# Shorter tail of the last expert pass: accumulator banks split by pick parity, finer last batches, split final norm and store

A Trainium2 kernel in raw Bass, reviewed for correctness before it was run.

## The reference

~~~python
import jax, jax.numpy as jnp
from jax import lax
import numpy as np
D_MODEL = 1024
BATCH = 1
SEQ = 256
DEPTH = 2
A_HEADS = 8
A_HEAD_DIM = 64
A_LATENT = 128
IDX_HEADS = 8
IDX_DIM = 32
TOPK_MAX = 256
Q_BLOCK = 128
R_HEADS = 4
R_DK = 128
R_DV = 128
R_CHUNK = 128
CONV_WIDTH = 31
P_HEADS = 8
P_NKEYS = 128
P_EXPERTS = P_NKEYS * P_NKEYS
P_QDIM = 256
P_TOPK = 16
P_TOKEN_BLOCK = 128
EPS = 1e-6
IN_SIZES = (A_HEADS * A_HEAD_DIM,
            A_LATENT,
            IDX_HEADS * IDX_DIM,
            IDX_DIM,
            IDX_HEADS,
            R_HEADS * R_DK,
            R_HEADS * R_DK,
            R_HEADS * R_DV,
            R_HEADS * R_DV)
W_IN_COLS = sum(IN_SIZES)
MIX_WIDTH = A_HEADS * A_HEAD_DIM + R_HEADS * R_DV
kernel_name = 'hybrid_dsa_retention_conformer_peer'
def rms_norm(x, g):
    xf = x.astype(jnp.float32)
    y = xf * lax.rsqrt(jnp.mean(xf * xf, axis=-1, keepdims=True) + EPS)
    return (y * g.astype(jnp.float32)).astype(x.dtype)
def layer_norm(x, g, b):
    xf = x.astype(jnp.float32)
    mu = jnp.mean(xf, axis=-1, keepdims=True)
    var = jnp.mean(jnp.square(xf - mu), axis=-1, keepdims=True)
    y = (xf - mu) * lax.rsqrt(var + EPS)
    return (y * g.astype(jnp.float32) + b.astype(jnp.float32)).astype(x.dtype)
def dsa_sparse_attention(q_a, c_kv, q_idx, k_idx, w_idx, w_uk, w_uv):
    B, L, _ = q_a.shape
    topk = min(TOPK_MAX, L // 4)
    n_blk = L // Q_BLOCK
    q_a = q_a.reshape(B, L, A_HEADS, A_HEAD_DIM)
    q_lat = jnp.einsum('bshd,hcd->bshc', q_a, w_uk)
    q_idx = q_idx.reshape(B, L, IDX_HEADS, IDX_DIM)
    w_idx = w_idx * (IDX_HEADS ** -0.5)
    to_blocks = lambda t: t.reshape((B, n_blk, Q_BLOCK) + t.shape[2:]).swapaxes(0, 1)
    key_pos = jnp.arange(L)
    scale = A_HEAD_DIM ** -0.5
    def block(args):
        ql, qi, wi, blk = args
        q_pos = blk * Q_BLOCK + jnp.arange(Q_BLOCK)
        rel = jax.nn.relu(jnp.einsum('bqhd,bsd->bqhs', qi, k_idx))
        score = jnp.einsum('bqhs,bqh->bqs', rel, wi)
        causal = key_pos[None, :] <= q_pos[:, None]
        score = jnp.where(causal[None], score, -jnp.inf)
        _, idx = lax.top_k(score, topk)
        valid = idx <= q_pos[None, :, None]
        c_sel = jax.vmap(lambda c, i: c[i])(c_kv, idx)
        logits = jnp.einsum('bqhc,bqkc->bqhk', ql, c_sel).astype(jnp.float32) * scale
        logits = jnp.where(valid[:, :, None, :], logits, -jnp.inf)
        p = jax.nn.softmax(logits, axis=-1).astype(c_sel.dtype)
        return jnp.einsum('bqhk,bqkc->bqhc', p, c_sel)
    o_lat = lax.map(block, (to_blocks(q_lat), to_blocks(q_idx), to_blocks(w_idx),
                            jnp.arange(n_blk)))
    o_lat = o_lat.swapaxes(0, 1).reshape(B, L, A_HEADS, A_LATENT)
    out = jnp.einsum('bshc,hcd->bshd', o_lat, w_uv)
    return out.reshape(B, L, A_HEADS * A_HEAD_DIM)
def rotary(x):
    L, d = x.shape[1], x.shape[-1]
    inv_freq = 1.0 / (10000.0 ** jnp.linspace(0.0, 1.0, d // 2, dtype=jnp.float32))
    ang = jnp.arange(L, dtype=jnp.float32)[:, None] * inv_freq[None, :]
    cos = jnp.cos(ang)[None, :, None, :]
    sin = jnp.sin(ang)[None, :, None, :]
    x1 = x[..., 0::2]
    x2 = x[..., 1::2]
    return jnp.stack([x1 * cos - x2 * sin, x1 * sin + x2 * cos], axis=-1).reshape(x.shape)
def chunkwise_retention(q, k, v):
    B, L, _ = q.shape
    C = R_CHUNK
    N = L // C
    f32 = jnp.float32
    q = rotary(q.astype(f32).reshape(B, L, R_HEADS, R_DK))
    k = rotary(k.astype(f32).reshape(B, L, R_HEADS, R_DK)) * (R_DK ** -0.5)
    v = v.astype(f32).reshape(B, L, R_HEADS, R_DV)
    log_g = jnp.log1p(-jnp.exp2(-5.0 - jnp.arange(R_HEADS, dtype=f32)))
    pos = jnp.arange(C, dtype=f32)
    diff = pos[:, None] - pos[None, :]
    decay = jnp.where(diff >= 0, jnp.exp(jnp.maximum(diff, 0.0)[None] * log_g[:, None, None]), 0.0)
    xi = jnp.exp((pos + 1.0)[None, :] * log_g[:, None])
    zeta = jnp.exp((C - 1.0 - pos)[None, :] * log_g[:, None])
    g_chunk = jnp.exp(C * log_g)
    chunks = lambda t: t.reshape(B, N, C, R_HEADS, t.shape[-1]).transpose(1, 0, 3, 2, 4)
    qc, kc, vc = chunks(q), chunks(k), chunks(v)
    inner = jnp.einsum('nbhce,nbhse->nbhcs', qc, kc) * decay
    inner = jnp.einsum('nbhcs,nbhse->nbhce', inner, vc)
    def step(state, inp):
        qn, kn, vn = inp
        cross = jnp.einsum('bhcd,bhde->bhce', qn, state) * xi[None, :, :, None]
        state = state * g_chunk[None, :, None, None] + jnp.einsum(
            'bhcd,bhce->bhde', kn * zeta[None, :, :, None], vn)
        return state, cross
    state0 = jnp.zeros((B, R_HEADS, R_DK, R_DV), f32)
    _, cross = lax.scan(step, state0, (qc, kc, vc))
    out = (inner + cross).transpose(1, 0, 3, 2, 4).reshape(B, L, R_HEADS, R_DV)
    mu = jnp.mean(out, axis=-1, keepdims=True)
    var = jnp.mean(jnp.square(out - mu), axis=-1, keepdims=True)
    return (out - mu) * lax.rsqrt(var + EPS)
def attention_retention_mixer(h, w_in, kv_norm, w_uk, w_uv, w_o):
    B, L, _ = h.shape
    proj = h @ w_in
    points = np.cumsum(IN_SIZES)[:-1].tolist()
    qa, ckv, qi, ki, wi, rq, rk, rv, rg = jnp.split(proj, points, axis=-1)
    ckv = rms_norm(ckv, kv_norm)
    a_out = dsa_sparse_attention(qa, ckv, qi, ki, wi, w_uk, w_uv)
    ret = chunkwise_retention(rq, rk, rv).reshape(B, L, R_HEADS * R_DV).astype(h.dtype)
    b_out = jax.nn.silu(rg) * ret
    return jnp.concatenate([a_out, b_out], axis=-1) @ w_o
def conformer_conv_module(h, w_pw1, b_pw1, w_dw, b_dw, ln_g, ln_b, w_pw2, b_pw2):
    D = h.shape[-1]
    a = h @ w_pw1 + b_pw1
    a = a[..., :D] * jax.nn.sigmoid(a[..., D:])
    y = lax.conv_general_dilated(a, w_dw[:, None, :], window_strides=(1,),
                                 padding=((CONV_WIDTH - 1, 0),),
                                 dimension_numbers=('NWC', 'WIO', 'NWC'),
                                 feature_group_count=D) + b_dw
    y = jax.nn.silu(layer_norm(y, ln_g, ln_b))
    return y @ w_pw2 + b_pw2
def peer_ffn(h, w_q, sub_keys, u, v):
    B, L, D = h.shape
    T = B * L
    xf = h.reshape(T, D)
    q = (xf @ w_q).reshape(T, P_HEADS, 2, P_QDIM // 2)
    s1 = jnp.einsum('thd,kd->thk', q[:, :, 0], sub_keys[0])
    s2 = jnp.einsum('thd,kd->thk', q[:, :, 1], sub_keys[1])
    v1, i1 = lax.top_k(s1, P_TOPK)
    v2, i2 = lax.top_k(s2, P_TOPK)
    cand = (v1[..., :, None] + v2[..., None, :]).reshape(T, P_HEADS, P_TOPK * P_TOPK)
    sv, ci = lax.top_k(cand, P_TOPK)
    e1 = jnp.take_along_axis(i1, ci // P_TOPK, axis=-1)
    e2 = jnp.take_along_axis(i2, ci % P_TOPK, axis=-1)
    eidx = (e1 * P_NKEYS + e2).reshape(T, P_HEADS * P_TOPK)
    gate = jax.nn.softmax(sv.astype(jnp.float32), axis=-1).astype(h.dtype).reshape(T, P_HEADS * P_TOPK)
    n_blk = T // P_TOKEN_BLOCK
    def block(args):
        xb, ib, gb = args
        hb = jnp.einsum('td,tkd->tk', xb, u[ib])
        act = jax.nn.gelu(hb, approximate=False) * gb
        return jnp.einsum('tk,tkd->td', act, v[ib])
    out = lax.map(block, (xf.reshape(n_blk, P_TOKEN_BLOCK, D),
                          eidx.reshape(n_blk, P_TOKEN_BLOCK, -1),
                          gate.reshape(n_blk, P_TOKEN_BLOCK, -1)))
    return out.reshape(B, L, D)
def setup_inputs(seed: int = 0) -> dict:
    key = jax.random.key(seed)
    ks = iter(jax.random.split(key, 32))
    n_even = (DEPTH + 1) // 2
    n_odd = DEPTH // 2
    D = D_MODEL
    def nrm(shape, scale):
        return jax.random.normal(next(ks), shape, jnp.float32) * scale
    def gain(shape):
        return 1.0 + nrm(shape, 0.01)
    return {
        'x': nrm((BATCH, SEQ, D), 1.0),
        'mix_norm_e': gain((n_even, D)),
        'w_in': nrm((n_even, D, W_IN_COLS), D ** -0.5),
        'kv_norm': gain((n_even, A_LATENT)),
        'w_uk': nrm((n_even, A_HEADS, A_LATENT, A_HEAD_DIM), A_HEAD_DIM ** -0.5),
        'w_uv': nrm((n_even, A_HEADS, A_LATENT, A_HEAD_DIM), A_LATENT ** -0.5),
        'w_o': nrm((n_even, MIX_WIDTH, D), MIX_WIDTH ** -0.5),
        'mix_norm_o': gain((n_odd, D)),
        'conv_w1': nrm((n_odd, D, 2 * D), D ** -0.5),
        'conv_b1': nrm((n_odd, 2 * D), 0.01),
        'conv_dw': nrm((n_odd, CONV_WIDTH, D), CONV_WIDTH ** -0.5),
        'conv_dw_b': nrm((n_odd, D), 0.01),
        'conv_ln_g': gain((n_odd, D)),
        'conv_ln_b': nrm((n_odd, D), 0.01),
        'conv_w2': nrm((n_odd, D, D), D ** -0.5),
        'conv_b2': nrm((n_odd, D), 0.01),
        'ffn_norm': gain((DEPTH, D)),
        'peer_wq': nrm((DEPTH, D, P_HEADS * P_QDIM), D ** -0.5),
        'peer_keys': nrm((DEPTH, 2, P_NKEYS, P_QDIM // 2), (P_QDIM // 2) ** -0.5),
        'peer_u': nrm((DEPTH, P_EXPERTS, D), D ** -0.5),
        'peer_v': nrm((DEPTH, P_EXPERTS, D), D ** -0.5),
        'final_norm': gain((D,)),
    }
def reference(x, mix_norm_e, w_in, kv_norm, w_uk, w_uv, w_o, mix_norm_o, conv_w1, conv_b1,
              conv_dw, conv_dw_b, conv_ln_g, conv_ln_b, conv_w2, conv_b2, ffn_norm,
              peer_wq, peer_keys, peer_u, peer_v, final_norm):
    for layer in range(DEPTH):
        j = layer // 2
        if layer % 2 == 0:
            h = rms_norm(x, mix_norm_e[j])
            x = x + attention_retention_mixer(h, w_in[j], kv_norm[j], w_uk[j], w_uv[j], w_o[j])
        else:
            h = rms_norm(x, mix_norm_o[j])
            x = x + conformer_conv_module(h, conv_w1[j], conv_b1[j], conv_dw[j], conv_dw_b[j],
                                          conv_ln_g[j], conv_ln_b[j], conv_w2[j], conv_b2[j])
        h = rms_norm(x, ffn_norm[layer])
        x = x + peer_ffn(h, peer_wq[layer], peer_keys[layer], peer_u[layer], peer_v[layer])
    return rms_norm(x, final_norm)
_drawn_inputs = setup_inputs
def setup_inputs(seed=0):
    import zlib
    import numpy as np
    out = dict(_drawn_inputs(seed))
    spreads = {}
    factors = {'kv_norm': 8.0,
     'mix_norm_o': 8.0,
     'conv_b1': 8.0,
     'conv_dw_b': 5.412,
     'conv_ln_g': 8.0,
     'conv_ln_b': 8.0,
     'conv_b2': 7.175,
     'ffn_norm': 8.0,
     'peer_wq': 3.087,
     'peer_keys': 3.084,
     'peer_u': 3.387,
     'peer_v': 3.053,
     'final_norm': 5.512}
    for name, (base, spread) in spreads.items():
        noise = np.random.default_rng([zlib.crc32(name.encode()), seed]).standard_normal(out[name].shape)
        drawn = base * np.exp(spread * noise) if base else spread * noise
        out[name] = __import__('jax').numpy.asarray(drawn.astype(out[name].dtype))
    for name, factor in factors.items():
        out[name] = (out[name] * factor).astype(out[name].dtype)
    return out
~~~

## The kernel before

This version passed the check below.

Parts that the change does not touch are left out, as marked.

~~~python
import concourse.bass as bass
from concourse import mybir
from contextlib import ExitStack
import numpy as np
P = 128
D = 1024
KD = D // P
TILES = 2
SEQ = TILES * P
LAYERS = 2
A_HEADS, A_DIM, LATENT = 8, 64, 128
I_HEADS, I_DIM = 8, 32
TOPK = SEQ // 4
R_HEADS, R_D = 4, 128
TAPS = 31
HIST = TAPS - 1
P_HEADS, P_TOP = 8, 16
PICKS = P_HEADS * P_TOP
EPS = 1e-6
C_QA = 0
C_CKV = C_QA + A_HEADS * A_DIM
C_QI = C_CKV + LATENT
C_KI = C_QI + I_HEADS * I_DIM
C_WI = C_KI + I_DIM
C_RQ = C_WI + I_HEADS
C_RK = C_RQ + R_HEADS * R_D
C_RV = C_RK + R_HEADS * R_D
C_RG = C_RV + R_HEADS * R_D
C_END = C_RG + R_HEADS * R_D
W_PARTS = [(C_CKV, C_RQ), (C_QA, C_CKV), (C_RQ, C_RK), (C_RK, C_RV), (C_RV, C_RG), (C_RG, C_END)]
RING = 16
AHEAD = 5
BATCH = 4
HALF = P // 2
COLS = D // 2
WCOLS = 256
WBUF = 2
MASKED = -(2.0 ** 126)
TAKEN = -(2.0 ** 127)
OFF = -1e30
LOWEST = -3e38
NORMS = [(0, 0), (0, 1), (1, 0), (1, 1), (2, 0), (3, 0), (2, 1), (3, 1), (4, 0), (4, 1)]
FIN = 8
GAIN_LOADS = [("norm", 0), ("norm", 2), ("norm", 4), ("bias", 0), ("norm", 5), ("norm", 6), ("bias", 1), ("norm", 7), ("norm", 8)]
SAME_GAIN = {1: 0, 3: 2, 9: 8}
X_OF_NORM = [0, 0, 1, 2, 3, 4, 5, 6, 7, 8]
# ... lines 47 to 56 left out
CHUNKS = weight_chunks()
SELECTIONS = [(0, 0), (0, 1), (0, 2), (1, 2), (0, 3), (1, 3), (1, 0), (1, 1)] + [(p, i) for p in (2, 3) for i in range(4)]
def nth_head(p, i, b):
    return 2 * SELECTIONS.index((p, i)) + b + 1
CONV_INS = [(0, 2), (0, 3), (1, 1), (1, 2), (1, 3), (2, 0), (2, 1), (2, 2)]
CONV_GATES = [(0, 3), (1, 0), (1, 2), (1, 3), (2, 0), (2, 1), (2, 2), (2, 3)]
CONV_GLUS = [(1, 1), (1, 5), (1, 13), (2, 1), (2, 5), (2, 9), (2, 13), (3, 1)]
CONV_TAPS = [(1, 6), (1, 9), (1, 12), (1, 15), (2, 2), (2, 5), (2, 7), (2, 10),
             (2, 12), (2, 15), (3, 1), (3, 4), (3, 6), (3, 9), (3, 11), (3, 14)]
CP_DW, CP_BA, CP_BG, CP_DWB, CP_G, CP_B = 0, KD * TAPS, KD * TAPS + KD, KD * TAPS + 2 * KD, KD * TAPS + 3 * KD, KD * TAPS + 4 * KD
CP = CP_B + KD
def hybrid_decoder_trunk_kernel(nc, x, gains, w_in, kv_norm, uk_t, uv_w, w_o, rot, decay,
                                w1, chan, w2, b2, wq, keys_t, experts0, experts1, out):
    f32, u32 = mybir.dt.float32, mybir.dt.uint32
    ALU, ACT, AX = mybir.AluOpType, mybir.ActivationFunctionType, mybir.AxisListType
# ... lines 72 to 75 left out
    with ctx:
        def sb(name, shape, dt=f32):
            return ctx.enter_context(nc.sbuf_tensor(name, shape, dt))
        def sem(name):
            return ctx.enter_context(nc.semaphore(name))
# ... lines 81 to 110 left out
        expo_sum = sb("expo_sum", [P, 2])
        gates = sb("gates", [P, TILES, PICKS])
        eidx = sb("eidx", [P, TILES, PICKS], u32)
        idx_now = sb("idx_now", [P, 2, RING], u32)
        hb = sb("hb", [P, RING])
        ge = sb("ge", [P, RING])
        act_v = sb("act_v", [P, RING])
        diag_all = sb("diag_all", [P, 8 * P])
        diag = diag_all[:, 0:2 * BATCH * HALF].rearrange("p (k c) -> p k c", k=2 * BATCH)
        cand = diag_all[:, 4 * P:8 * P].rearrange("p (h a b) -> p h a b", h=2, a=P_TOP)
        ident2 = sb("ident2", [P, HALF])
        ss = sb("ss", [P, len(NORMS)])
        root = sb("root", [P, len(NORMS)])
        rstd = sb("rstd", [P, len(NORMS)])
        ring_flat = ring[:, :, :].rearrange("p r c -> p (r c)")
        at = [0]
        def in_ring(*dims):
            n = int(np.prod(dims))
            v = ring_flat[:, at[0]:at[0] + n]
            at[0] += n
            names = "abcd"[:len(dims)]
            sizes = {names[i]: dims[i] for i in range(len(dims) - 1)}
            return v if len(dims) == 1 else v.rearrange(f"p ({' '.join(names)}) -> p {' '.join(names)}", **sizes)
        w_part = [in_ring(KD, b - a) for a, b in W_PARTS]
        w_end = at[0]
        at[0] = 0
        rel = [in_ring(I_HEADS * P * (t + 1)) for t in range(TILES)]
        at[0] = 0
        logit, p_t, o_t = [in_ring(A_HEADS * P)], [in_ring(1, A_HEADS * P)], [in_ring(A_HEADS * P)]
# ... lines 140 to 144 left out
        at[0] = KD * (C_RQ - C_CKV)
        ql_t = [h_tok[:, 0, :], in_ring(A_HEADS * P)]
        logit.append(in_ring(A_HEADS * SEQ))
        assert at[0] <= KD * (C_RQ - C_CKV + C_CKV)
# ... lines 149 to 189 left out
        side = ctx.enter_context(nc.psum_tensor("side", [P, 4, 512], f32))
# ... lines 191 to 193 left out
        pm = ctx.enter_context(nc.psum_tensor("pm", [P, 4 * 512], f32))
# ... lines 195 to 217 left out
        w_loaded = [sem(f"w_loaded{i}") for i in range(WBUF)]
        q_ps, q_t_ready, s_ps, s_read, topk_on = sem("q_ps"), sem("q_t_ready"), sem("s_ps"), sem("s_read"), sem("topk_on")
        lead_ready, gate_exp = sem("lead_ready"), sem("gate_exp")
        gathered = [sem(f"gathered{r}") for r in range(RING)]
        idx_copied, may_gather = sem("idx_copied"), sem("may_gather")
        picks_ready = [sem(f"picks_ready{t}") for t in range(TILES)]
        dots_ready, act_ready, diag_ready, v_multiplied = (sem(n) for n in ("dots_ready", "act_ready", "diag_ready", "v_multiplied"))
        pw_ps, sig_ready, glu_ready = sem("pw_ps"), sem("sig_ready"), sem("glu_ready")
        conv_steps, mu_ps, yc_ready, ysq_ready, var_ps, root_ready, u_ready, zsig_ready, z_ready = (
            sem(n) for n in ("conv_steps", "mu_ps", "yc_ready", "ysq_ready", "var_ps", "root_ready", "u_ready", "zsig_ready", "z_ready"))
        w2_ps = sem("w2_ps")
        stored = sem("stored")
        block = ctx.enter_context(nc.Block())
        retention_ps = [side[:, 0:2, :], pm[:, 512:1536].rearrange("p (b c) -> p b c", b=2)]
        retained_ps = [side_flat[:, 1024:1536], pm[:, 1536:2048]]
        b_t_at = [side_flat[:, 0:512], pm[:, 0:512]]
        absorbed_ps = [side[:, 0:2, :], pm[:, 1024:2048].rearrange("p (b c) -> p b c", b=2)]
        logits_at = [side_flat[:, 0:A_HEADS * P], pm[:, 0:A_HEADS * SEQ]]
        p_t_at = [side_flat[:, 1024:2048], pm[:, :]]
        o_at = [side_flat[:, 0:1024], pm[:, 512:1536]]
        a_at = [side_flat[:, 1536:2048], pm[:, 1536:2048]]
        wo_at = [[side_flat[:, c * 512:c * 512 + WCOLS] for c in range(4)], [pm[:, c % 2 * 512:c % 2 * 512 + WCOLS] for c in range(4)]]
        def norm_at(e):
            return side_flat[:, 1024:2048] if e == 2 else pm[:, 1024:2048] if e == 1 else pm[:, 0:1024]
        def head_slot(h):
            return (h % 2) * 2 + h // 2
        PROJ = [("ckv", 0, 0), ("ckv", 1, 0), ("qi", 0, 0), ("ki", 0, 0), ("qi", 1, 0), ("ki", 1, 0), ("qa", 0, 1), ("c_t", 0, 0),
                ("rq", 0, 2), ("rk", 0, 3), ("rv", 0, 4), ("rg", 0, 5),
                ("qa", 1, 1), ("rk", 1, 3), ("rq", 1, 2), ("rv", 1, 4), ("rg", 1, 5)]
        def job_of(kind, i=0):
            return next(n for n, (k, j, _) in enumerate(PROJ) if (k, j) == (kind, i))
        @block.sync
        def _(sp):
            for t in range(TILES):
                sp.dma_start(x_tok[:, t, :], x[t * P:(t + 1) * P, :]).then_inc(x_loaded[t], 16)
                if t == 0:
                    sp.dma_start(gain[:, 0, :], gains[0:1, :].broadcast_to([P, D])).then_inc(gain_loaded[0], 16)
            for i, (a, b) in enumerate(W_PARTS):
                sp.dma_start(w_part[i].rearrange("p k c -> p (k c)"), w_in[:, KD * a:KD * b]).then_inc(w_in_loaded[i], 16)
                if i == 0:
                    sp.dma_start(kvg, kv_norm.broadcast_to([P, LATENT])).then_inc(uk_loaded, 16)
                    sp.dma_start(ukt_sb, uk_t).then_inc(uk_loaded, 16)
                    sp.dma_start(uvw_sb, uv_w).then_inc(uk_loaded, 16)
                    sp.dma_start(rot_sb, rot).then_inc(rot_loaded, 16)
                    sp.dma_start(decay_sb[0], decay[:, :, 0:P]).then_inc(decay_loaded, 16)
            sp.dma_start(keys_sb[:, :, :, :], keys_t).then_inc(small_loaded, 16)
            sp.dma_start(chan_sb[:, :], chan).then_inc(small_loaded, 16)
            def load_gain(kind, e):
                g = GAIN_LOADS.index((kind, e))
                if g >= 2:
                    user, of = GAIN_LOADS[g - 2]
                    of = max([of] + [n for n, first in SAME_GAIN.items() if user == "norm" and first == of])
                    sp.wait_ge(h_ready if user == "norm" else bias_added, of + 1)
                row = gains[NORMS[e][0]:NORMS[e][0] + 1, :] if kind == "norm" else b2
                sp.dma_start(gain[:, g % 2, :], row.broadcast_to([P, D])).then_inc(gain_loaded[g % 2], 16)
            def multiplied(n):
                kind, p, c = CHUNKS[n]
# ... lines 275 to 278 left out
                return (wo_ps if kind == "o" else w2_ps), p * 4 + c + 1
            def load_chunks(kind, p, first, end):
                view = {"o": w_o, "q": wq_l[p // 2], "w1": w1, "w2": w2}[kind]
                for c in range(first, end):
                    n = CHUNKS.index((kind, p, c))
                    if n >= WBUF:
                        sp.wait_ge(*multiplied(n - WBUF))
                    else:
                        sp.wait_ge(ret_s_ready, 1)
                    sp.dma_start(wbuf[:, n % WBUF, :, :].rearrange("p k c -> p (k c)"), view[:, c, :]) \
                      .then_inc(w_loaded[n % WBUF], 16)
            load_gain("norm", 2)
            load_chunks("o", 0, 0, 2)
            sp.wait_ge(ql_ps, 2)
            sp.wait_ge(taken_ready, 2)
            sp.dma_start(decay_sb[1], decay).then_inc(decay_loaded, 16)
            load_chunks("o", 0, 2, 4)
            load_chunks("q", 0, 0, 4)
            load_chunks("o", 1, 0, 4)
            load_chunks("q", 0, 4, 8)
            load_gain("norm", 4)
            load_chunks("q", 1, 0, 4)
            load_gain("bias", 0)
            load_chunks("w1", 0, 0, KD)
            load_gain("norm", 5)
            load_chunks("w2", 0, 0, 4)
            load_chunks("q", 2, 0, 2)
            load_gain("norm", 6)
            load_chunks("q", 2, 2, 6)
            load_gain("bias", 1)
            load_chunks("w1", 1, 0, 2)
            load_chunks("q", 2, 6, 8)
            load_chunks("w1", 1, 2, KD)
            load_gain("norm", 7)
            load_chunks("w2", 1, 0, 4)
            load_chunks("q", 3, 0, 2)
            load_gain("norm", 8)
            load_chunks("q", 3, 2, 8)
            for t in range(TILES):
                sp.wait_ge(h_ready, FIN + t + 1)
                sp.dma_start(out[t * P:(t + 1) * P, :], h_tok[:, t, :]).then_inc(stored, 16)
            sp.wait_ge(stored, 16 * TILES)
        @block.gpsimd
        def _(pool):
            pool.memset(ident[:, :], 1.0)
            pool.memset(mean_w[:, :], 1.0 / D)
            pool.memset(eps[:, :], EPS)
            pool.iota(iota16[:, :], [[1, P_TOP]], base=0, channel_multiplier=0,
                      allow_small_or_imprecise_dtypes=True).then_inc(const_ready, 1)
            pool.wait_ge(const_ready, 1)
            pool.affine_select(out=ident[:, :], in_=ident[:, :], compare_op=ALU.is_equal, fill=0.0, base=0,
                               pattern=[[-1, P]], channel_multiplier=1).then_inc(const_ready, 1)
            pool.wait_ge(const_ready, 2)
            pool.tensor_tensor(ident2[:, :], ident[:, 0:HALF], ident[:, HALF:P], ALU.add).then_inc(const_ready, 1)
            c0 = C_KI - C_CKV
            pool.wait_ge(w_in_loaded[0], 16)
# ... lines 335 to 337 left out
            last.then_inc(ki_copied, 1)
            for t in range(TILES):
                s = P * (t + 1)
                for src, ready, fill, done in ((score, score_ready, MASKED, causal_ready), (mask, taken_ready, OFF, mask_ready)):
                    pool.wait_ge(ready, t + 1)
                    pool.affine_select(out=src[:, t, 0:s], in_=src[:, t, 0:s], compare_op=ALU.is_ge, fill=fill,
                                       base=P * t, pattern=[[-1, s]], channel_multiplier=1).then_inc(done, 1)
            def gathers(p, first, pairs):
                layer, t = p // 2, p % 2
                rounds = PICKS // RING
                with pool.Fori(0, pairs) as i:
                    for half in range(2):
                        r0 = p * rounds + first + half
                        if p != 1:
                            pool.wait_ge(picks_ready[t], i * 2 + (layer * rounds + half + 1))
                        pool.wait_ge(v_multiplied, i * (2 * RING) + (r0 * RING + 1))
                        pool.sem_inc(may_gather, 1)
                        pool.tensor_copy(idx_now[:, half, :], eidx[:, t, ds(i * (2 * RING) + (first + half) * RING, RING)]) \
                            .then_inc(idx_copied, 1)
                        pool.wait_ge(idx_copied, i * 2 + (r0 + 1))
                        for r in range(RING):
                            freed = r0 * RING + r + 1
                            pool.wait_ge(v_multiplied, i * (2 * RING) + freed)
                            if r0 == 0 and r in in_use:
                                if in_use[r]:
# ... lines 363 to 365 left out
                            if r >= AHEAD:
                                pool.wait_ge(gathered[r - AHEAD], i * 32 + 16 * (r0 + 1))
                            elif p or half:
                                pool.wait_ge(gathered[r - AHEAD + RING], i * 32 + 16 * r0)
                            pool.sem_inc(may_gather, 1)
                            pool.indirect_dma_start(ring[:, r, :], None, table[layer],
# ... lines 372 to 382 left out
        def _(act):
            def norm(e):
                t = NORMS[e][1]
                if e < 2:
                    act.wait_ge(x_loaded[t], 16)
                else:
                    act.wait_ge(x_ready, X_OF_NORM[e])
                act.activation(h_tok[:, t, :], x_tok[:, t, :], ACT.Square, accum_out=ss[:, e:e + 1])
                act.drain()
                act.activation(root[:, e:e + 1], ss[:, e:e + 1], ACT.Sqrt, bias=eps[:, :], scale=1.0 / D).then_inc(norm_root, 1)
            def keep_h_t(e, dst):
                act.wait_ge(h_t_ps, e + 1)
# ... lines 395 to 406 left out
            def keep_latents(t):
# ... lines 408 to 413 left out
                act.drain()
                act.activation(c_root[:, t:t + 1], c_ss[:, t:t + 1], ACT.Sqrt, bias=eps[:, :], scale=1.0 / LATENT).then_inc(ckv_root, 1)
            def keep_index(t):
                ps, done = read("qi", t)
# ... lines 418 to 434 left out
            def root_of_group_norm(t):
                g = slice(t * R_HEADS, (t + 1) * R_HEADS)
                act.wait_ge(gn_var, t + 1)
                act.activation(gn_root[:, g], gn_mv[:, g, 1:2].rearrange("p g s -> p (g s)"), ACT.Sqrt, bias=eps[:, :]).then_inc(gn_rooted, 1)
            def keep_retained(t):
                act.wait_ge(b_t_ps, t + 1)
# ... lines 441 to 476 left out
            def keep_input(e):
                keep_h_t(e, hc_t[:, :, :] if e in (3, 4, 6) else h_t[:, :, :])
            def keep_query(p, i, b):
                act.wait_ge(q_ps, nth_head(p, i, b))
                act.copy(q_t[:, b, :], ps_q[:, b, :]).then_inc(q_t_ready, 1)
            def keep_queries(p, i):
                for b in range(2):
                    keep_query(p, i, b)
            def gate_exps(p, i, pair=(0, 1)):
                for b in pair:
                    act.wait_ge(lead_ready, nth_head(p, i, b))
                    act.activation(expo[:, b, :], lead[:, b, :], ACT.Exp, accum_out=expo_sum[:, b:b + 1]).then_inc(gate_exp, 1)
            def expert_round(p, i, between=None):
                t = p % 2
                for b in range(RING // BATCH):
                    n0 = p * PICKS + b * BATCH
                    c = slice(b * BATCH, (b + 1) * BATCH)
                    act.wait_ge(dots_ready, i * RING + (n0 + BATCH))
                    act.activation(ge[:, c], hb[:, c], ACT.Gelu)
                    act.drain()
                    for j in range(BATCH):
                        r = b * BATCH + j
                        last = act.activation(act_v[:, r:r + 1], ge[:, r:r + 1], ACT.Copy,
                                              scale=gates[:, t, ds(i * RING + r, 1)])
                    last.then_inc(act_ready, BATCH)
                    act.drain()
                    act.wait_ge(v_multiplied, i * RING + (RING + n0 - BATCH))
                    for j in range(BATCH):
                        r = b * BATCH + j
                        act.activation(diag[:, (b % 2) * BATCH + j, :], ident2[:, :], ACT.Copy,
                                       scale=act_v[:, r:r + 1]).then_inc(diag_ready, 1)
                    if between:
                        between(b)
                act.drain()
            def gate_of_glu(t, n):
                c = n % 4
                act.wait_ge(pw_ps, t * KD + n + 1)
                act.wait_ge(glu_ready, t * KD + n + 1)
                act.activation(gate_sig[:, c, :], pm[:, c % 2 * 512 + P:c % 2 * 512 + 2 * P], ACT.Sigmoid,
                               bias=chan_sb[:, CP_BG + n:CP_BG + n + 1]).then_inc(sig_ready, 1)
            def conv_square(t):
                act.wait_ge(yc_ready, t + 1)
                act.activation(z_t[:, :, :], y_t[:, :, :], ACT.Square).then_inc(ysq_ready, 1)
            def conv_root(t):
                act.wait_ge(var_ps, t + 1)
                act.activation(rstd_y[:, :], pm[:, P:2 * P], ACT.Sqrt, bias=eps[:, :]).then_inc(root_ready, 1)
            def conv_swish(t):
                act.wait_ge(u_ready, t + 1)
                act.activation(z_t[:, :, :], y_t[:, :, :], ACT.Sigmoid).then_inc(zsig_ready, 1)
            def conv_beside(t, i, b):
                if (i, b) in CONV_GATES:
                    gate_of_glu(t, CONV_GATES.index((i, b)))
                elif (i, b) == (4, 0):
                    conv_square(t)
# ... lines 531 to 581 left out
            root_of_group_norm(1)
            gate_of_retention(1)
            keep_retained(1)
            for i in range(8):
                expert_round(0, i, lambda b: first_beside(i, b))
                if i == 0:
                    gate_exps(0, 1)
            for p in (1, 2, 3):
                for i in range(8):
                    expert_round(p, i, lambda b: beside(p, i, b))
            act.activation(root[:, 9:10], eps[:, :], ACT.Sqrt)
            act.drain()
            norm(9)
        @block.vector
        def _(dve):
            def norm(e):
                t = NORMS[e][1]
                dve.wait_ge(norm_root, e + 1)
                dve.reciprocal(rstd[:, e:e + 1], root[:, e:e + 1])
                dve.drain()
                g = GAIN_LOADS.index(("norm", SAME_GAIN.get(e, e)))
                dve.wait_ge(gain_loaded[g % 2], 16 * (g // 2 + 1))
                dve.scalar_tensor_tensor(out=h_tok[:, t, :], in0=x_tok[:, t, :], scalar=rstd[:, e:e + 1],
                                         in1=gain[:, g % 2, :], op0=ALU.mult, op1=ALU.mult).then_inc(h_ready, 1)
            dve.sem_inc(s_read, 2)
            dve.sem_inc(glu_ready, 2)
            norm(0)
            norm(1)
            dve.wait_ge(uk_loaded, 48)
            for t in range(TILES):
                dve.wait_ge(ckv_root, t + 1)
                dve.reciprocal(c_rstd[:, t:t + 1], c_root[:, t:t + 1])
                dve.drain()
                dve.scalar_tensor_tensor(out=c_tok[:, t, :], in0=ckv_raw[:, t, :], scalar=c_rstd[:, t:t + 1],
                                         in1=kvg, op0=ALU.mult, op1=ALU.mult).then_inc(c_ready, 1)
            def rotary(t, j):
                n = job_of(("rq", "rk")[j], t)
# ... lines 619 to 628 left out
                dve.tensor_tensor(rqk[:, j, :, 0, tok], rot_cos[:, 0, :, :], rot_sin[:, 0, :, :], ALU.subtract)
                dve.tensor_tensor(rqk[:, j, :, 1, tok], rot_cos[:, 1, :, :], rot_sin[:, 1, :, :], ALU.add).then_inc(rot_ready, 1)
                dve.drain()
            def swish_of_retention(t):
# ... lines 633 to 644 left out
            def take_top(t):
                s = P * (t + 1)
                dve.wait_ge(causal_ready, t + 1)
                for _ in range(TOPK // 8):
# ... lines 649 to 651 left out
                    dve.drain()
                dve.tensor_scalar(mask[:, t, 0:s], score[:, t, 0:s], TAKEN, OFF, ALU.not_equal, ALU.mult).then_inc(taken_ready, 1)
            def decay_scores(t):
                dve.wait_ge(ret_s_ps, t + 1)
                dve.wait_ge(decay_loaded, 16 * (t + 1))
                w = P * (t + 1)
                dve.tensor_tensor(s_t[t].rearrange("p (b h) c -> p b h c", b=2),
                                  retention_ps[t][:, :, 0:2 * w].rearrange("p b (h c) -> p b h c", h=2),
                                  decay_sb[t].rearrange("p (b h) c -> p b h c", b=2), ALU.mult).then_inc(ret_s_ready, 1)
            def group_norm(t):
                ps = retained_ps[t]
# ... lines 663 to 677 left out
            def gate_retained(t):
                dve.drain()
                dve.tensor_tensor(b_tok[t], b_tok[t], rg[:, t, :], ALU.mult).then_inc(b_ready, 1)
            def logits(t):
                s = P * (t + 1)
# ... lines 683 to 692 left out
            def probs(t):
# ... lines 694 to 699 left out
                dve.drain()
                dve.tensor_tensor(lg, lg, row_inv.unsqueeze(2).broadcast_to([P, A_HEADS, s]), ALU.mult).then_inc(prob_ready, 1)
                dve.drain()
            def add_projected(t, c):
                dve.wait_ge(wo_ps, 4 * t + c + 1)
                xs = x_tok[:, t, c * WCOLS:(c + 1) * WCOLS]
                dve.tensor_tensor(xs, xs, wo_at[t][c], ALU.add).then_inc(projected_added, 1)
                if c == 3:
                    dve.drain().then_inc(x_ready, 1)
            index_scores(0)
            take_top(0)
# ... lines 711 to 797 left out
            def put_picks(p, t, i, pair):
                for b in pair:
                    dve.wait_ge(gate_exp, nth_head(p, i, b))
                    dve.reciprocal(expo_sum[:, b:b + 1], expo_sum[:, b:b + 1])
                dve.drain()
                for b in pair:
                    dve.tensor_reduce(e12[:, b, :, :], onehot[:, b, :, :, :], AX.X, ALU.add)
                    dve.tensor_scalar(gates[:, t, ds(i * (2 * P_TOP) + b * P_TOP, P_TOP)], expo[:, b, :],
                                      expo_sum[:, b:b + 1], None, ALU.mult)
                dve.drain()
                for b in pair:
                    dve.scalar_tensor_tensor(out=eidx[:, t, ds(i * (2 * P_TOP) + b * P_TOP, P_TOP)], in0=e12[:, b, 0, :],
                                             scalar=float(P), in1=e12[:, b, 1, :], op0=ALU.mult, op1=ALU.add).then_inc(picks_ready[t], 1)
                dve.drain()
            def expert_round(p, i, between=None):
                t = p % 2
                rounds = PICKS // RING
                for r in range(RING):
                    if between:
                        between(r)
                    dve.wait_ge(gathered[r], i * 16 + 16 * (p * rounds + 1))
                    dve.scalar_tensor_tensor(out=ring[:, r, 0:D], in0=ring[:, r, 0:D], scalar=1.0, in1=h_tok[:, t, :],
                                             op0=ALU.mult, op1=ALU.mult, accum_out=hb[:, r:r + 1]).then_inc(dots_ready, 1)
            def close_sum(p):
                t = p % 2
                dve.wait_ge(v_multiplied, RING + (p + 1) * PICKS)
                for i in range(2):
                    rows = slice(i * HALF, (i + 1) * HALF)
                    for c in range(2):
                        xs = x_tok[rows, t, c * COLS:(c + 1) * COLS]
                        dve.tensor_tensor(xs, xs, acc[i][c][rows, :], ALU.add)
                dve.drain()
                for i in range(2):
                    rows, others = slice(i * HALF, (i + 1) * HALF), slice((1 - i) * HALF, (2 - i) * HALF)
                    for c in range(2):
                        xs = x_tok[rows, t, c * COLS:(c + 1) * COLS]
                        last = dve.tensor_tensor(xs, xs, acc[i][c][others, :], ALU.add)
                last.then_inc(x_ready, 1)
            def glu_history(t):
                if t:
                    dve.tensor_copy(glu[:, :, 0:HIST], glu[:, :, P:P + HIST])
                    dve.drain()
                else:
                    dve.wait_ge(small_loaded, 32)
                    dve.memset(glu[:, :, 0:HIST], 0.0)
            def conv_glu(t, c):
                dve.wait_ge(sig_ready, t * KD + c + 1)
                dve.scalar_tensor_tensor(out=glu[:, c, HIST:HIST + P], in0=pm[:, c % 2 * 512:c % 2 * 512 + P],
                                         scalar=chan_sb[:, CP_BA + c:CP_BA + c + 1], in1=gate_sig[:, c % 4, :],
                                         op0=ALU.add, op1=ALU.mult).then_inc(glu_ready, 1)
            def conv_taps(t, q, s):
                for w in range(s * 8, min(s * 8 + 8, TAPS)):
                    for c in range(2 * q, 2 * q + 2):
                        src, dst = glu[:, c, w:w + P], y_t[:, c, :]
                        tap = chan_sb[:, CP_DW + c * TAPS + w:CP_DW + c * TAPS + w + 1]
                        if w == 0:
                            dve.wait_ge(glu_ready, 2 + t * KD + c + 1)
                            step = dve.tensor_scalar(dst, src, tap, chan_sb[:, CP_DWB + c:CP_DWB + c + 1], ALU.mult, ALU.add)
                        else:
                            dve.wait_ge(conv_steps, (4 * t + q) * 2 * TAPS + 2 * (w - 1) + c % 2 + 1)
                            step = dve.scalar_tensor_tensor(out=dst, in0=src, scalar=tap, in1=dst, op0=ALU.mult, op1=ALU.add)
                        step.then_inc(conv_steps, 1)
            def conv_centre(t):
                dve.wait_ge(mu_ps, t + 1)
# ... lines 862 to 873 left out
            def conv_gate(t):
                dve.wait_ge(zsig_ready, t + 1)
                dve.tensor_tensor(z_t[:, :, :], z_t[:, :, :], y_t[:, :, :], ALU.mult).then_inc(z_ready, 1)
            def conv_out(t):
                g = GAIN_LOADS.index(("bias", t))
                dve.wait_ge(gain_loaded[g % 2], 16 * (g // 2 + 1))
                dve.tensor_tensor(x_tok[:, t, :], x_tok[:, t, :], gain[:, g % 2, :], ALU.add).then_inc(bias_added, 1)
                dve.drain()
                for c in range(4):
                    dve.wait_ge(w2_ps, 4 * t + c // 2 * 2 + 2)
                    xs = x_tok[:, t, c * WCOLS:(c + 1) * WCOLS]
                    dve.tensor_tensor(xs, xs, pm[:, c * WCOLS:(c + 1) * WCOLS], ALU.add)
                dve.drain().then_inc(x_ready, 1)
            dve.wait_ge(const_ready, 2)
            norm(2)
# ... lines 889 to 925 left out
            def beside(p, i, r):
# ... lines 927 to 932 left out
                if p > 1:
                    if i == 0 and r in (9, 11, 13, 15):
                        heads_step(p, 2, (r - 9) // 2)
                    if (i, r) == (1, 2):
                        heads_step(p, 2, 4)
                    at = ((4, 6), (4, 8), (4, 12), (4, 15), (5, 3)) if p == 2 else ((2, 1), (2, 3), (2, 5), (2, 7), (2, 12))
                    if (i, r) in at:
                        heads_step(p, 3, at.index((i, r)))
                if p < 3:
                    conv_beside(p - 1, i, r)
                    if i >= 6 and r in (9, 11, 13, 15):
                        heads_step(p + 1, i - 6, (r - 9) // 2)
                    if (i, r) == (7, 2):
                        heads_step(p + 1, 0, 4)
            expert_round(0, 0)
            heads(0, 1)
            for c in range(2):
                add_projected(1, c)
            for i in range(1, 8):
                expert_round(0, i, lambda r: first_beside(i, r))
            for p in (1, 2, 3):
                for i in range(8):
                    expert_round(p, i, lambda r: beside(p, i, r))
            close_sum(3)
            norm(9)
        @block.tensor
        def _(pe):
            def norm_h_t(e):
                t = NORMS[e][1]
                pe.wait_ge(h_ready, e + 1)
                for k in range(KD):
                    last = pe.transpose(norm_at(e)[:, k * P:(k + 1) * P], h_tok[:, t, k * P:(k + 1) * P], ident[:, :])
                last.then_inc(h_t_ps, 1)
            def product(dst, lhs, rhs):
                for k in range(KD):
                    last = pe.matmul(dst, lhs(k), rhs(k), start=(k == 0), stop=(k == KD - 1))
                return last
            pe.sem_inc(v_multiplied, RING)
            pe.wait_ge(const_ready, 2)
            norm_h_t(0)
# ... lines 973 to 1006 left out
            def transpose_latents():
                n = job_of("c_t", 0)
                pe.wait_ge(proj_read[n % 4], n // 4)
                pe.wait_ge(c_ready, TILES)
                for t in range(TILES):
                    last = pe.transpose(pm[:, (n % 4) * 512 + t * P:(n % 4) * 512 + (t + 1) * P], c_tok[:, t, :], ident[:, :])
# ... lines 1013 to 1146 left out
            def queries(p, i, b):
                w = chunk("q", 0 if p == 1 and i >= 2 else p, 2 * i + b)
                pe.wait_ge(s_read, nth_head(p, i, b))
                of_tile = hc_t if p == 1 else h_t
                for j in range(2):
                    last = product(ps_q[:, b, j * P:(j + 1) * P], lambda k: w[:, k, j * P:(j + 1) * P], lambda k: of_tile[:, k, :])
# ... lines 1153 to 1155 left out
                for j in range(2):
                    last = pe.matmul(ps_s[:, b, j * P:(j + 1) * P], q_t[:, b, j * P:(j + 1) * P], keys_sb[:, p // 2, j, :], start=True, stop=True)
                last.then_inc(s_ps, 1)
            def both_queries(p, i):
                for b in range(2):
                    queries(p, i, b)
            def both_scores(p, i):
                for b in range(2):
                    scores(p, i, b)
            def expert_round(p, i, between=None):
                if p and i == 0:
                    pe.wait_ge(x_ready, (0, 3, 5, 7)[p])
                for r0 in range(0, RING, 2):
                    n = p * PICKS + i * RING + r0
                    pe.wait_ge(diag_ready, n + 2)
                    for c in range(2):
                        for r in (r0, r0 + 1):
                            for half in range(2):
                                rows = slice(half * HALF, (half + 1) * HALF)
                                j = (half + r) % 2
                                step = pe.matmul(acc[half][c][j * HALF:(j + 1) * HALF, :], diag[rows, r % (2 * BATCH), :],
                                                 ring[rows, r, D + c * COLS:D + (c + 1) * COLS],
                                                 start=(i == 0 and r0 == 0), stop=(i == 7 and r0 == RING - 2))
                            if c:
                                step.then_inc(v_multiplied, 1)
                    if between and (r0 + 2) % BATCH == 0:
                        between(r0 // BATCH)
            def conv_in(t, c):
                w = chunk("w1", t, c)
                pe.wait_ge(glu_ready, t * KD + c + 1)
                for j in range(2):
                    last = product(pm[:, c % 2 * 512 + j * P:c % 2 * 512 + (j + 1) * P],
                                   lambda k: w[:, k, j * P:(j + 1) * P], lambda k: hc_t[:, k, :])
                last.then_inc(pw_ps, 1)
            def conv_mean(t):
                pe.wait_ge(conv_steps, (t + 1) * KD * TAPS)
                product(pm[:, 0:P], lambda k: mean_w[:, :], lambda k: y_t[:, k, :]).then_inc(mu_ps, 1)
            def conv_variance(t):
                pe.wait_ge(ysq_ready, t + 1)
# ... lines 1195 to 1267 left out
def rotary_table():
    freq = (1.0 / (np.float32(10000.0) ** np.linspace(0.0, 1.0, R_D // 2, dtype=np.float32))).astype(np.float32)
    ang = (np.tile(freq, 2)[:, None] * np.arange(SEQ, dtype=np.float32)[None, :]).astype(np.float32)
# ... lines 1271 to 1277 left out
def kernel(**inputs):
# ... lines 1279 to 1312 left out
    args = [nc.dram_tensor(n, v.shape, mybir.dt.from_np(v.dtype), kind="ExternalInput").ap() for n, v in arrays.items()]
    out = nc.dram_tensor("out_dram", (SEQ, D), mybir.dt.float32, kind="ExternalOutput").ap()
# ... lines 1315 to 1318 left out
~~~

## The change

The change shortens the serial tail after the last expert round. Accumulator banks are now split by even and odd picks rather than by row half, so the odd banks of the last pass finish after pick 13 and can be added to `x_tok` while the last two picks still multiply into the even banks. The last round is cut into batches 4, 4, 4, 2, 1, 1. The final RMS norm of tile 1 is computed in two column halves, each stored from its own queue, SP and ACT.

~~~diff
--- before.py
+++ after.py
@@ -28,8 +28,9 @@
 C_RG = C_RV + R_HEADS * R_D
 C_END = C_RG + R_HEADS * R_D
 W_PARTS = [(C_CKV, C_RQ), (C_QA, C_CKV), (C_RQ, C_RK), (C_RK, C_RV), (C_RV, C_RG), (C_RG, C_END)]
 RING = 16
+LAST = (3, 7)
 AHEAD = 5
 BATCH = 4
 HALF = P // 2
 COLS = D // 2
@@ -121,8 +122,10 @@
         ident2 = sb("ident2", [P, HALF])
         ss = sb("ss", [P, len(NORMS)])
         root = sb("root", [P, len(NORMS)])
         rstd = sb("rstd", [P, len(NORMS)])
+        last_ss = sb("last_ss", [P, 2])
+        last_mean = sb("last_mean", [P, 1])
         ring_flat = ring[:, :, :].rearrange("p r c -> p (r c)")
         at = [0]
         def in_ring(*dims):
             n = int(np.prod(dims))
@@ -226,8 +229,9 @@
         conv_steps, mu_ps, yc_ready, ysq_ready, var_ps, root_ready, u_ready, zsig_ready, z_ready = (
             sem(n) for n in ("conv_steps", "mu_ps", "yc_ready", "ysq_ready", "var_ps", "root_ready", "u_ready", "zsig_ready", "z_ready"))
         w2_ps = sem("w2_ps")
         stored = sem("stored")
+        last_ps, last_sum, last_half = sem("last_ps"), sem("last_sum"), sem("last_half")
         block = ctx.enter_context(nc.Block())
         retention_ps = [side[:, 0:2, :], pm[:, 512:1536].rearrange("p (b c) -> p b c", b=2)]
         retained_ps = [side_flat[:, 1024:1536], pm[:, 1536:2048]]
         b_t_at = [side_flat[:, 0:512], pm[:, 0:512]]
@@ -238,8 +242,11 @@
         a_at = [side_flat[:, 1536:2048], pm[:, 1536:2048]]
         wo_at = [[side_flat[:, c * 512:c * 512 + WCOLS] for c in range(4)], [pm[:, c % 2 * 512:c % 2 * 512 + WCOLS] for c in range(4)]]
         def norm_at(e):
             return side_flat[:, 1024:2048] if e == 2 else pm[:, 1024:2048] if e == 1 else pm[:, 0:1024]
+        def batches(p, i):
+            ends = (0, 4, 8, 12, 14, 15, 16) if (p, i) == LAST else (0, 4, 8, 12, 16)
+            return list(zip(ends, ends[1:]))
         def head_slot(h):
             return (h % 2) * 2 + h // 2
         PROJ = [("ckv", 0, 0), ("ckv", 1, 0), ("qi", 0, 0), ("ki", 0, 0), ("qi", 1, 0), ("ki", 1, 0), ("qa", 0, 1), ("c_t", 0, 0),
                 ("rq", 0, 2), ("rk", 0, 3), ("rv", 0, 4), ("rg", 0, 5),
@@ -313,12 +320,13 @@
             load_chunks("w2", 1, 0, 4)
             load_chunks("q", 3, 0, 2)
             load_gain("norm", 8)
             load_chunks("q", 3, 2, 8)
-            for t in range(TILES):
-                sp.wait_ge(h_ready, FIN + t + 1)
-                sp.dma_start(out[t * P:(t + 1) * P, :], h_tok[:, t, :]).then_inc(stored, 16)
-            sp.wait_ge(stored, 16 * TILES)
+            sp.wait_ge(h_ready, FIN + 1)
+            sp.dma_start(out[0:P, :], h_tok[:, 0, :]).then_inc(stored, 16)
+            sp.wait_ge(last_half, 1)
+            sp.dma_start(out[P:2 * P, 0:COLS], h_tok[:, 1, 0:COLS]).then_inc(stored, 16)
+            sp.wait_ge(stored, 16 * 3)
         @block.gpsimd
         def _(pool):
             pool.memset(ident[:, :], 1.0)
             pool.memset(mean_w[:, :], 1.0 / D)
@@ -487,24 +495,21 @@
                     act.wait_ge(lead_ready, nth_head(p, i, b))
                     act.activation(expo[:, b, :], lead[:, b, :], ACT.Exp, accum_out=expo_sum[:, b:b + 1]).then_inc(gate_exp, 1)
             def expert_round(p, i, between=None):
                 t = p % 2
-                for b in range(RING // BATCH):
-                    n0 = p * PICKS + b * BATCH
-                    c = slice(b * BATCH, (b + 1) * BATCH)
-                    act.wait_ge(dots_ready, i * RING + (n0 + BATCH))
-                    act.activation(ge[:, c], hb[:, c], ACT.Gelu)
+                for b, (first, end) in enumerate(batches(p, i)):
+                    n0 = p * PICKS + i * RING
+                    act.wait_ge(dots_ready, n0 + end)
+                    act.activation(ge[:, first:end], hb[:, first:end], ACT.Gelu)
                     act.drain()
-                    for j in range(BATCH):
-                        r = b * BATCH + j
+                    for r in range(first, end):
                         last = act.activation(act_v[:, r:r + 1], ge[:, r:r + 1], ACT.Copy,
-                                              scale=gates[:, t, ds(i * RING + r, 1)])
-                    last.then_inc(act_ready, BATCH)
+                                              scale=gates[:, t, i * RING + r:i * RING + r + 1])
+                    last.then_inc(act_ready, end - first)
                     act.drain()
-                    act.wait_ge(v_multiplied, i * RING + (RING + n0 - BATCH))
-                    for j in range(BATCH):
-                        r = b * BATCH + j
-                        act.activation(diag[:, (b % 2) * BATCH + j, :], ident2[:, :], ACT.Copy,
+                    act.wait_ge(v_multiplied, n0 + RING + end - 2 * BATCH)
+                    for r in range(first, end):
+                        act.activation(diag[:, r % (2 * BATCH), :], ident2[:, :], ACT.Copy,
                                        scale=act_v[:, r:r + 1]).then_inc(diag_ready, 1)
                     if between:
                         between(b)
                 act.drain()
@@ -590,9 +595,18 @@
                 for i in range(8):
                     expert_round(p, i, lambda b: beside(p, i, b))
             act.activation(root[:, 9:10], eps[:, :], ACT.Sqrt)
             act.drain()
-            norm(9)
+            act.wait_ge(last_sum, 1)
+            act.activation(h_tok[:, 1, 0:COLS], x_tok[:, 1, 0:COLS], ACT.Square, accum_out=last_ss[:, 0:1])
+            act.drain()
+            act.activation(last_mean[:, :], last_ss[:, 0:1], ACT.Identity, bias=eps[:, :], scale=1.0 / D)
+            act.wait_ge(last_sum, 2)
+            act.activation(h_tok[:, 1, COLS:D], x_tok[:, 1, COLS:D], ACT.Square, accum_out=last_ss[:, 1:2])
+            act.drain()
+            act.activation(root[:, 9:10], last_ss[:, 1:2], ACT.Sqrt, bias=last_mean[:, :], scale=1.0 / D).then_inc(norm_root, 1)
+            act.wait_ge(last_half, 2)
+            act.dma_start(out[P:2 * P, COLS:D], h_tok[:, 1, COLS:D]).then_inc(stored, 16)
         @block.vector
         def _(dve):
             def norm(e):
                 t = NORMS[e][1]
@@ -817,23 +831,39 @@
                         between(r)
                     dve.wait_ge(gathered[r], i * 16 + 16 * (p * rounds + 1))
                     dve.scalar_tensor_tensor(out=ring[:, r, 0:D], in0=ring[:, r, 0:D], scalar=1.0, in1=h_tok[:, t, :],
                                              op0=ALU.mult, op1=ALU.mult, accum_out=hb[:, r:r + 1]).then_inc(dots_ready, 1)
-            def close_sum(p):
-                t = p % 2
-                dve.wait_ge(v_multiplied, RING + (p + 1) * PICKS)
-                for i in range(2):
-                    rows = slice(i * HALF, (i + 1) * HALF)
-                    for c in range(2):
-                        xs = x_tok[rows, t, c * COLS:(c + 1) * COLS]
-                        dve.tensor_tensor(xs, xs, acc[i][c][rows, :], ALU.add)
-                dve.drain()
+            def add_even(t, c):
+                xs = x_tok[:, t, c * COLS:(c + 1) * COLS]
+                return dve.tensor_tensor(xs, xs, acc[0][c], ALU.add)
+            def add_odd(t):
                 for i in range(2):
                     rows, others = slice(i * HALF, (i + 1) * HALF), slice((1 - i) * HALF, (2 - i) * HALF)
                     for c in range(2):
                         xs = x_tok[rows, t, c * COLS:(c + 1) * COLS]
-                        last = dve.tensor_tensor(xs, xs, acc[i][c][others, :], ALU.add)
-                last.then_inc(x_ready, 1)
+                        last = dve.tensor_tensor(xs, xs, acc[1][c][others, :], ALU.add)
+                return last
+            def close_sum(p):
+                t = p % 2
+                dve.wait_ge(v_multiplied, RING + (p + 1) * PICKS)
+                for c in range(2):
+                    add_even(t, c)
+                dve.drain()
+                add_odd(t).then_inc(x_ready, 1)
+            def finish():
+                dve.wait_ge(v_multiplied, RING + 4 * PICKS - 2)
+                add_odd(1)
+                dve.drain()
+                for c in range(2):
+                    dve.wait_ge(last_ps, c + 1)
+                    add_even(1, c).then_inc(last_sum, 1)
+                dve.wait_ge(norm_root, 10)
+                dve.reciprocal(rstd[:, 9:10], root[:, 9:10])
+                dve.drain()
+                for c in range(2):
+                    cols = slice(c * COLS, (c + 1) * COLS)
+                    dve.scalar_tensor_tensor(out=h_tok[:, 1, cols], in0=x_tok[:, 1, cols], scalar=rstd[:, 9:10],
+                                             in1=gain[:, GAIN_LOADS.index(("norm", 8)) % 2, cols], op0=ALU.mult, op1=ALU.mult).then_inc(last_half, 1)
             def glu_history(t):
                 if t:
                     dve.tensor_copy(glu[:, :, 0:HIST], glu[:, :, P:P + HIST])
                     dve.drain()
@@ -952,10 +982,9 @@
                 expert_round(0, i, lambda r: first_beside(i, r))
             for p in (1, 2, 3):
                 for i in range(8):
                     expert_round(p, i, lambda r: beside(p, i, r))
-            close_sum(3)
-            norm(9)
+            finish()
         @block.tensor
         def _(pe):
             def norm_h_t(e):
                 t = NORMS[e][1]
@@ -1164,23 +1193,28 @@
                     scores(p, i, b)
             def expert_round(p, i, between=None):
                 if p and i == 0:
                     pe.wait_ge(x_ready, (0, 3, 5, 7)[p])
-                for r0 in range(0, RING, 2):
-                    n = p * PICKS + i * RING + r0
-                    pe.wait_ge(diag_ready, n + 2)
-                    for c in range(2):
-                        for r in (r0, r0 + 1):
-                            for half in range(2):
-                                rows = slice(half * HALF, (half + 1) * HALF)
-                                j = (half + r) % 2
-                                step = pe.matmul(acc[half][c][j * HALF:(j + 1) * HALF, :], diag[rows, r % (2 * BATCH), :],
-                                                 ring[rows, r, D + c * COLS:D + (c + 1) * COLS],
-                                                 start=(i == 0 and r0 == 0), stop=(i == 7 and r0 == RING - 2))
-                            if c:
-                                step.then_inc(v_multiplied, 1)
-                    if between and (r0 + 2) % BATCH == 0:
-                        between(r0 // BATCH)
+                last_pick = (RING - 1, RING - 3) if (p, i) == LAST else (RING - 2, RING - 1)
+                for b, (first, end) in enumerate(batches(p, i)):
+                    for r0 in range(first, end, 2):
+                        pair = range(r0, min(r0 + 2, end))
+                        pe.wait_ge(diag_ready, p * PICKS + i * RING + pair[-1] + 1)
+                        for c in range(2):
+                            for r in pair:
+                                odd = r % 2 if (p, i) != LAST or r < RING - 1 else 0
+                                for half in range(2):
+                                    rows = slice(half * HALF, (half + 1) * HALF)
+                                    j = (half + odd) % 2
+                                    step = pe.matmul(acc[odd][c][j * HALF:(j + 1) * HALF, :], diag[rows, r % (2 * BATCH), :],
+                                                     ring[rows, r, D + c * COLS:D + (c + 1) * COLS],
+                                                     start=(i == 0 and r0 == 0), stop=(i == 7 and r == last_pick[odd]))
+                                if c and ((p, i) != LAST or r < RING - 1):
+                                    step.then_inc(v_multiplied, 1)
+                                elif (p, i) == LAST and r == RING - 1:
+                                    step.then_inc(last_ps, 1)
+                    if between:
+                        between(b)
             def conv_in(t, c):
                 w = chunk("w1", t, c)
                 pe.wait_ge(glu_ready, t * KD + c + 1)
                 for j in range(2):
~~~

## The check

The check is the build for the chip, then a run in the instruction-level simulator with its race detector on. The run must end, and the outputs must be finite and agree with the reference within bounds. The ways it can end:

A. it passes
B. a data race: two accesses to the same memory (SBUF, PSUM or DRAM) that nothing orders, a PSUM bank conflict among them
C. a semaphore race: a wait that different increments can meet, or an increment or clear that is not ordered with a wait and can change what the wait sees
D. deadlock or hang: instructions wait on each other for ever, whether the build finds the cycle, the simulator stops, or the run times out
E. NaN or inf turns up in an output or on the way
F. wrong values: finite, but they differ from the reference by more than the check allows
G. a read of memory that was never written or still holds another tile's data, or an access out of bounds
H. the build refuses the kernel: no space, an operand or instruction that the hardware rules do not allow, or a check of the builder such as low-precision accumulation
I. the chip stops the program with an error

## The review, before the run

**Accumulator map.** `acc[odd][c]` with `j = (half + odd) % 2` puts even picks of row half h at partitions h of `acc[0]`. Odd picks of half h go to the opposite partitions of `acc[1]`. `add_even` reads `acc[0][c]` straight and `add_odd` reads `acc[1][c][others, :]`, so both match. The last pick, 15, is forced to `odd = 0`, where j equals half, and `add_even` covers it.

**Start and stop.** `start` fires only at i = 0, r0 = 0, once for each bank and partition half. The two starts in a bank clear different quadrants, as before. `last_pick` is (14, 15) normally and (15, 13) in the last round. Each group therefore stops at its true last matmul.

**v_multiplied.** It starts at 16. After pick 13 of the last round it is 16 + 496 + 14 = 526, and `finish` waits for `RING + 4 * PICKS - 2` = 526. Pick 15 no longer increments it, so the maximum is 527. The largest remaining waits are ACT's 496 + 16 + 16 - 8 = 520 and the gathers' 512, so nothing starves.

**last_ps.** Pick 15 increments it once for each c, on the second half's matmul. `add_even(1, 0)` runs while PE may still write `acc[0][1]`, which is another bank. `add_odd` reads `acc[1]` while PE writes only `acc[0]`. No cross-engine bank conflict follows.

**diag slots.** ACT waits for `n0 + RING + end - 2 * BATCH`, meaning picks up to end - 9 are done. That is exactly the old owner of slot `(end - 1) % 8`. For batch (12, 14) this means picks 0 to 5 are done, and slots 4 and 5 are free. PE waits for `pair[-1] + 1`, which also holds for the single-pick batches.

**Final norm.** `x_tok` is written by `add_odd`, drained, then written by `add_even`, which increments `last_sum`. ACT squares each half after `last_sum` 1 and 2. Drains stand between each accumulator and its reader, and the second drain also covers `last_mean`. Root = sqrt(ss1/D + ss0/D + eps) is right. `norm_root` reaches 10 as before. The ACT scratch in `h_tok[:, 1]` comes after all DVE dots and before the DVE rewrite, which waits for `norm_root` 10.

**Gain.** `norm(8)` already waited for slot 0, and no later load replaces it.

**Stores.** SP waits for `h_ready` 9, and nothing visible waits for the dropped tenth increment. `last_half` 1 and 2 guard the two half stores. `stored` must reach 48, which needs all three DMAs, though they come from two queues. The regions of `out` are disjoint.

**Deadlock.** DVE needs picks 13 and 15 from PE, and PE needs `diag_ready` from ACT. ACT waits for `last_sum` only after its last batch. There is no cycle.

**between.** In the last round it is called with b up to 5. The selections for p = 3 end early in the pass and conv work is for p < 3, so no step should match at i = 7. The ACT and PE bodies of `beside` are not visible.

**Least trusted place.** PE now writes one bank from both row tiles, for example (0, 0) and (64, 64) on `acc[0][c]`. Before, each bank belonged to one row half. The Trainium skill's PSUM page quotes a vendor warning that different row tiles must not access one bank at once, but its measured error is for one bank and one quadrant. Here the quadrants are disjoint, and each bank and quadrant keeps a single row tile.

**Space.** Twelve bytes per partition and three semaphores are added to a kernel that already packs SBUF tightly. A refusal is possible but unlikely.

Chances: A 85%, B 5%, C 2%, D 2%, E 1%, F 2%, G 1%, H 2%, I 0%.

Forecast: A

## The result

The version passed the check. It also gave the right result on a Trainium2 chip.

## Which parts matter

Each of these was run through the same check:

- the change without its part at lines 491 to 594 (from `for b in range(RING // BATCH):`) of the kernel before: deadlocked ("DeadlockException: Deadlock detected! / simulate(): machine quiescent with 8 timeline(s) still parked — deadlock: /   core 0 I-11290: parked on SemWait { wait: SyncWait { sync_type: semaphore, id: 97, ant_name: Some("barrier_Pool_Activation_PE_DVE_SP_release"), wait_mode: sem_ge_imm, wait_value: Some(1), wait_reg: None }, receive_overhead_ns: 12 }")

## Why

**Odd banks read while the pass still multiplies.** DVE's `finish` waits for `RING + 4 * PICKS - 2`, which is 526. `v_multiplied` starts at 16. Passes 0 to 2 and seven rounds of pass 3 add 384 + 112, and picks 0 to 13 of the last round add 14, giving exactly 526.

PE puts the increment on the second half's matmul at c = 1, so both column halves of pick 13 are then issued and finished. After that the expert matmuls write only `acc[0]`: pick 14 is even, and pick 15 is redirected by `odd = r % 2 if (p, i) != LAST or r < RING - 1 else 0`. Had pick 15 kept its parity, nothing would keep PE's write to `acc[1]` apart from the read by `add_odd(1)` (not run).

**Even banks.** Pick 15 raises `last_ps` once per column half, and `add_even(1, c)` waits for `c + 1`. Each half is 512 fp32 columns, a whole bank. So DVE can read `acc[0][0]` while PE fills `acc[0][1]`, provided `acc` is bank-aligned; its definition is left out.

**Layout and sums.** With `j = (half + odd) % 2`, `acc[0]` holds the rows straight and `acc[1]` holds them swapped. `add_even` and `add_odd` read them that way. Pick 15, with `odd` 0, lands straight and is added by `add_even`. Each bank × quadrant gets its start once per pass, from pick 0 or pick 1. The Trainium skill's PSUM page says such a start clears only the quadrants it writes, so the two starts in one bank do not harm each other.

**Diagonal slots.** ACT waits for `n0 + RING + end - 2 * BATCH`. For the batch (14, 15) that is 496 + 16 + 15 - 8 = 519, so picks 0 to 6 are done and slot 6 is free. The largest such wait is 520, below the final 527, although pick 15 no longer raises `v_multiplied`.

**Final norm.** `add_odd` is drained before `add_even`, and each `add_even` raises `last_sum`. ACT squares a half only after its own count, and drains before each accumulator is read. The drain after the second Square also covers `last_mean`. DVE overwrites `h_tok[:, 1, ...]` only after `norm_root` reaches 10, which follows both Squares. The two half stores wait for `last_half` 1 and 2, and `stored` must reach 48 from all three stores.

**Counts that were dropped together.** `close_sum(3)` gave the eighth `x_ready`, which `X_OF_NORM[9]` names. The new version drops that increment, and ACT's `norm(9)`, which waited for it, is dropped too.

The run with ACT's part left out deadlocked. Its range, lines 491 to 594, covers both the batch loop and `norm(9)`. In that version, ACT leaves its last expert round and enters `norm(9)`, waiting for `x_ready` 8. DVE leaves its last round and runs `finish`, which never raises `x_ready`. It adds the halves and then waits for `norm_root` 10, which only ACT's `norm(9)` would raise, after its wait. SP waits in turn for `last_half` 1 from DVE. Had ACT got past, `stored` would still stop at 32, because ACT's store is gone.

**Not settled.** The printed message names only an instruction parked on the closing barrier's release, so the wait on `x_ready` comes from counting. The part left out joins the batch split and the tail. By the counts the old batch loop alone would still work with the new PE loop, but that was not run. No timing is shown.

## On a chip

The new map lets matmuls from both row halves write different quadrants of one PSUM bank. The Trainium skill's PSUM page quotes a vendor warning against different row tiles sharing a bank, while its measured collision is for one bank and one quadrant, so a simulator pass alone would leave this open. Here the chip run gave the right result; it does not show how often such writes overlapped in time.

## The review in hindsight

The forecast was right, and the deciding steps were numeric. The 526 count, with pick 15 forced to `odd = 0`, closed the early read of the odd banks. The wait for `end - 2 * BATCH` closed the reuse of the `diag` slots. Neither the simulator nor the chip run contradicted the bank and quadrant argument for the two row halves.

There is one real gap. The review checked the dropped increment of `h_ready` ("nothing visible waits for the dropped tenth increment") but never counted `x_ready`, whose eighth increment vanished with `close_sum(3)`. `X_OF_NORM = [0, 0, 1, 2, 3, 4, 5, 6, 7, 8]` shows that `norm(9)` was its waiter, and the diff shows that ACT's `norm(9)` was removed as well. By the counts, that pairing is what the deadlocked run exposes; ACT's store, the third part of `stored`, is a second missing count that the run would not have got as far as. The chance given to a refusal over space was cautious; the build accepted the kernel.

## What to carry to other kernels

When a change replaces the last use of a shared helper, list every semaphore that helper raised or waited for, and match each lost increment with a removed wait on the other engine. Putting back one engine's side alone can hang the kernel, as the run with the ACT part left out did. When an accumulator is read before its pass ends, count the exact semaphore value after the last matmul into that bank, and check that each later matmul goes to another bank or quadrant, or waits for the read.
